# A change to a kernel

A Trainium2 kernel in raw Bass. Each change is traced through the code before it is run; then its result is given, and at the end why.

## The inputs

From the reference program:

~~~python
D_MODEL = 1024
BATCH = 1
SEQ = 256
DEPTH = 2
MEM_LEN = 256
POOL_WIDTH = D_MODEL // 2
POOL_GROUPS = 4
POOL_WINDOWS = (2, 4, 8, 16)
POOL_GROUP_IN = POOL_WIDTH // POOL_GROUPS
POOL_GROUP_OUT = D_MODEL // POOL_GROUPS
CONV_WIDTH = D_MODEL // 2
CONV_KERNEL = 31
IN_COLS = POOL_WIDTH + 2 * CONV_WIDTH + 2 * D_MODEL
N_XHEADS = 4
XHEAD_DIM = D_MODEL // N_XHEADS
D_FF = 2816
N_EXPERTS = 8
TOP_K = 2
N_DENSE = (DEPTH + 1) // 2
N_MOE = DEPTH // 2
EPS = 1e-6
kernel_name = "hybrid_pool_conformer_xattn_moe_trunk"
_drawn_inputs = setup_inputs
def setup_inputs(seed: int = 0) -> dict:
    key = jax.random.key(seed)
    ks = iter(jax.random.split(key, 32))
    f32 = jnp.float32
    def w(shape, fan_in):
        return jax.random.normal(next(ks), shape, f32) * (fan_in ** -0.5)
    def gain(shape):
        return 1.0 + 0.01 * jax.random.normal(next(ks), shape, f32)
    def bias(shape):
        return 0.01 * jax.random.normal(next(ks), shape, f32)
    return {
        "x": jax.random.normal(next(ks), (BATCH, SEQ, D_MODEL), f32),
        "mem": jax.random.normal(next(ks), (BATCH, MEM_LEN, D_MODEL), f32),
        "g_mix": gain((DEPTH, D_MODEL)),
        "w_in": w((DEPTH, D_MODEL, IN_COLS), D_MODEL),
        "w_pool": w((DEPTH, POOL_GROUPS, POOL_GROUP_IN, POOL_GROUP_OUT), POOL_GROUP_IN),
        "pool_scale": 1.0 + 0.02 * jax.random.normal(next(ks), (DEPTH, D_MODEL), f32),
        "w_dw": w((DEPTH, CONV_KERNEL, 1, CONV_WIDTH), CONV_KERNEL),
        "b_dw": bias((DEPTH, CONV_WIDTH)),
        "conv_ln_g": gain((DEPTH, CONV_WIDTH)),
        "conv_ln_b": bias((DEPTH, CONV_WIDTH)),
        "w_conv_out": w((DEPTH, CONV_WIDTH, D_MODEL), CONV_WIDTH),
        "w_mix_out": w((DEPTH, D_MODEL, D_MODEL), D_MODEL),
        "g_xattn": gain((DEPTH, D_MODEL)),
        "g_mem": gain((DEPTH, D_MODEL)),
        "w_xq": w((DEPTH, D_MODEL, D_MODEL), D_MODEL),
        "w_xkv": w((DEPTH, D_MODEL, 2 * D_MODEL), D_MODEL),
        "w_xo": w((DEPTH, D_MODEL, D_MODEL), D_MODEL),
        "g_ffn": gain((DEPTH, D_MODEL)),
        "w_ffn_gu": w((N_DENSE, D_MODEL, 2 * D_FF), D_MODEL),
        "w_ffn_down": w((N_DENSE, D_FF, D_MODEL), D_FF),
        "w_router": w((N_MOE, D_MODEL, N_EXPERTS), D_MODEL),
        "b_router": bias((N_MOE, N_EXPERTS)),
        "w_moe_gu": w((N_MOE, N_EXPERTS, D_MODEL, 2 * D_FF), D_MODEL),
        "w_moe_down": w((N_MOE, N_EXPERTS, D_FF, D_MODEL), D_FF),
        "g_final": gain((D_MODEL,)),
    }
def setup_inputs(seed=0):
    import zlib
    import numpy as np
    out = dict(_drawn_inputs(seed))
    spreads = {}
    factors = {'g_mix': 3.067,
     'conv_ln_g': 6.317,
     'conv_ln_b': 4.026,
     'g_xattn': 8.0,
     'g_mem': 8.0,
     'g_final': 185.002,
     'g_ffn': 8.0,
     'b_router': 64.0}
    for name, (base, spread) in spreads.items():
        noise = np.random.default_rng([zlib.crc32(name.encode()), seed]).standard_normal(out[name].shape)
        drawn = base * np.exp(spread * noise) if base else spread * noise
        out[name] = jnp.asarray(drawn.astype(out[name].dtype))
    for name, factor in factors.items():
        out[name] = (out[name] * factor).astype(out[name].dtype)
    return out
~~~

## The kernel

This version passes the check below. Parts that the changes do not touch are left out, as marked.

~~~python
from contextlib import ExitStack
import concourse.bass as bass
from concourse import mybir
F32 = mybir.dt.float32
F32R = mybir.dt.float32r
I32 = mybir.dt.int32
ALU = mybir.AluOpType
ACT = mybir.ActivationFunctionType
X_AXIS = mybir.AxisListType.X
P = 128
EPS = 1e-6
UNIT = 2048
RING_A = 4
# ... lines 14 to 17 left out
        self.used = [0] * 8
        self.of = {}
        self.before = {}
        self.last = [None] * 8
    def add(self, label, bank):
        self.used[bank] += 1
        assert label not in self.of, label
        self.of[label] = (bank, self.used[bank])
        self.before[label], self.last[bank] = self.last[bank], label
def stream_plan(depth, n_blocks):
    units = []
    for L in range(depth):
# ... lines 30 to 49 left out
def trunk(nc, x, mem, g_mix, w_in, w_pool, pool_scale, w_dw, b_dw, conv_ln_g, conv_ln_b, w_conv_out,
          w_mix_out, g_xattn, g_mem, w_xq, w_xkv, w_xo, g_ffn, w_ffn_gu, w_ffn_down, w_router,
          b_router, w_moe_gu, w_moe_down, g_final, out):
    DEPTH, D = g_mix.shape
    S = x.shape[1]
    KC = D // P
    NT = S // P
# ... lines 57 to 64 left out
    FF = w_ffn_down.shape[1]
    FB = 256
    NB = FF // FB
    NE = w_moe_gu.shape[1]
# ... lines 69 to 71 left out
    NA = len(units)
# ... lines 73 to 76 left out
    plan = BankPlan()
    plan.add(("vec",), 0)
    def norm_id(kind, L):
        return {"mix": (0, 4), "mem": (1, 1), "xattn": (2, 5), "ffn": (3, 6), "final": (7, 7)}[kind][L]
    def plan_norm(kind, L, at=(4, 5, 6, 7), pieces=range(4)):
# ... lines 82 to 85 left out
    for (kind, L, j) in units:
        if kind in ("a", "b"):
# ... lines 88 to 100 left out
        elif kind in ("mix", "xo") and j % 2 == 0:
# ... lines 102 to 117 left out
        if (kind, j) in (("mix", 2), ("q", 0)):
# ... lines 119 to 121 left out
        if (kind, L, j) in (("xo", 1, 3), ("gu", 0, 0)):
# ... lines 123 to 131 left out
        if kind == "gu" and j % 2 == 1:
            plan.add(("hT", L, j // 2), 2)
            if j == 1:
                for t in range(NT):
                    for n in range(2):
                        plan.add(("ffn", L, n, t), 4 + 2 * n + t)
# ... lines 138 to 150 stand in the diff
        per.add(("gu", b), b % 2)
        if b == 1:
            per.add(("PT",), 7)
        if b:
            per.add(("hT", b - 1), 2)
        if b == 1:
# ... lines 157 to 164 stand in the diff
    raw_use, slot_uses = [], [0] * RING_M
    for n in range(NA):
        slot_uses[n % RING_A] += 1
# ... lines 168 to 170 left out
    with ExitStack() as ctx:
        def sb(name, shape, dt=F32):
            return ctx.enter_context(nc.sbuf_tensor(name, shape, dt))
        def sem(name):
            return ctx.enter_context(nc.semaphore(name))
        bank = [ctx.enter_context(nc.psum_tensor(f"bank{b}", [P, 512], F32)) for b in range(8)]
        bank_full = [sem(f"bank_full{b}") for b in range(8)]
# ... lines 178 to 211 left out
        xs = sb("xs", [P, NT, D])
        xn = sb("xn", [P, NT, D])
        XH = sb("XH", [P, KC, S], F32R)
        XL = sb("XL", [P, KC, S], F32R)
        MH = sb("MH", [P, KC * S], F32R)
        ML = sb("ML", [P, KC * S], F32R)
        mTh = MH[:, :].rearrange("p (c s) -> p c s", s=S)
        mTl = ML[:, :].rearrange("p (c s) -> p c s", s=S)
        xnh = MH[:, :].rearrange("p (t d) -> p t d", t=NT)
        xnl = ML[:, :].rearrange("p (t d) -> p t d", t=NT)
        SH = sb("SH", [P, CC, S], F32R)
        SL = sb("SL", [P, CC, S], F32R)
        yh = SH[:, :, :].rearrange("p (n a) s -> p n (a s)", n=2)
        yl = SL[:, :, :].rearrange("p (n a) s -> p n (a s)", n=2)
# ... lines 226 to 231 stand in the diff
        PMr = hTh[:, 1, :].rearrange("p (t s) -> p t s", t=NT)
        PT = hTl[:, 1, :]
        ident = sb("ident", [P, P])
        upper = sb("upper", [P, P])
        ones = sb("ones", [P, P])
        iota = sb("iota", [P, P])
# ... lines 238 to 243 left out
        rs = sb("rs", [P, 8, NT])
        wr = sb("wr", [P, KC, NE])
        wrh = sb("wrh", [P, KC, NE], F32R)
        wrl = sb("wrl", [P, KC, NE], F32R)
        brow = sb("brow", [1, NE])
        bias = sb("bias", [P, NE])
        lgT = sb("lgT", [NE, S])
        rq = sb("rq", [P, NT])
        unused = sb("unused", [P, 4])
        lg = sb("lg", [P, 12, NT, NE])
        m12 = sb("m12", [P, 8, NT])
        slotT = sb("slotT", [P, NT, 2 * NE + 1])
        combT = sb("combT", [P, NT, 2 * NE])
        cur = sb("cur", [P, 2, NT])
        cnts = sb("cnts", [P, 4])
        n_it = sb("n_it", [1, 1], I32)
# ... lines 260 to 275 left out
        mem_in_s, rows_in, router_in, grow_in, gfin_in = (sem(n) for n in (
            "mem_landed", "rows_in", "router_in", "grow_in", "gfin_in"))
        c_id0, c_id, c_one, c_iota, c_cnt0, c_cnt, c_pad, vec_ready = (sem(n) for n in (
# ... lines 279 to 281 left out
        sq_done, var_ready, rstd_ready, xn_ready, ht_hi, ht_lo = (sem(n) for n in (
# ... lines 283 to 290 left out
        zc_ready, z_ready, z_hi, z_lo, x_add, kT_ready, v_ready, qT_ready = (sem(n) for n in (
# ... lines 292 to 294 left out
        silu_done, h_ready, hT_hi, hT_lo = (sem(n) for n in ("silu_done", "h_ready", "hT_hi", "hT_lo"))
        tab_ready, xnh_ready, xnl_ready, wr_hi, wr_lo, route, ex_ready, sel_ready = (sem(n) for n in (
            "table_ready", "xnh_ready", "xnl_ready", "wr_hi", "wr_lo", "route", "ex_ready", "sel_ready"))
        zero_ready, rq_ready, lgT_ready = sem("zero_ready"), sem("rq_ready"), sem("lgT_ready")
# ... lines 299 to 305 stand in the diff
            return bank_full[b], k
        def mfull(label, it):
            b, k = per.of[label]
            return bank_full[b], it * per.used[b] + (base[b] + k)
        def bk(label):
            return bank[(plan.of.get(label) or per.of.get(label))[0]]
# ... lines 312 to 330 left out
        for (kind, j) in moe:
# ... lines 332 to 344 left out
        XN = {("mix", 0): 0, ("mem", 0): 1, ("mix", 1): 2, ("ffn", 1): 3}
        def xadd(L, stage, i):
            return 12 * L + {"mix": 0, "xo": 4, "ffn": 8}[stage] + i + 1
        def read(label):
            kind, *r = label
            if kind == "vec":
                return vec_ready, 1
            if kind == "norm":
                N, b = r
# ... lines 354 to 361 stand in the diff
            if kind in ("mix", "xo", "ffn"):
                return x_add, xadd(L, kind, 2 * r[1] + r[2] if kind != "ffn" else 2 * r[2] + r[1])
            return {
# ... lines 365 to 381 left out
        def mread(label, back, it):
            kind, *r = label
            s, n, k = {
                "gu": lambda b: (h_ready, NB, 2 * NB + b + 1),
# ... lines 386 to 392 stand in the diff
        def wsrc(kind, L, j):
            if kind in ("a", "b", "pin", "gate"):
                c0 = {"pin": 0, "a": CW, "b": 2 * CW, "gate": 3 * CW}[kind] + j * 256
# ... lines 396 to 413 left out
        def wdst(kind, slot):
# ... lines 415 to 419 left out
            if kind == "gu":
                return r.rearrange("p (k s f) -> p k s f", k=4, s=2)
# ... lines 422 to 427 stand in the diff
        @block.sync
        def _(sp):
            for t in range(NT):
                sp.dma_start(xs[:, t, :], x[0].rearrange("(t p) d -> p t d", p=P)[:, t]).then_inc(x_in[t], 16)
# ... lines 432 to 440 left out
            for n, (kind, L, j) in enumerate(units):
                if n >= RING_A:
                    sp.wait_ge(lo_ready, n - RING_A + 1)
                dst, src = wdst(kind, n % RING_A), wsrc(kind, L, j)
# ... lines 445 to 449 left out
            def load_expert_unit(e, i):
# ... lines 451 to 453 left out
                if kind == "gu":
                    w = w_moe_gu[0].rearrange("e (k p) (s f) -> e p k s f", p=P, s=2)
                    k0, f0 = 4 * (j % 2), (j // 2) * FB
                    for h in range(2):
                        src = w[bass.ds(e, 1), :, k0:k0 + 4, h, f0:f0 + FB].rearrange("o p k f -> (o p) k f")
                        sp.dma_start(dst[:, :, h, :], src).then_inc(raw_landed[s], 16)
                else:
                    w = w_moe_down[0].rearrange("e (b k p) n -> e b p k n", k=2, p=P)
                    src = w[bass.ds(e, 1), j].rearrange("o p k n -> (o p) k n")
# ... lines 463 to 490 left out
        for n, (kind, L, j) in enumerate(units):
# ... lines 492 to 495 left out
        for i, (kind, j) in enumerate(moe):
# ... lines 497 to 499 left out
        def _(pool):
            g = nc.gpsimd
            g.memset(ident[:, :], 0.0).then_inc(c_id0, 1)
            g.memset(upper[:, :], 1.0).then_inc(c_id0, 1)
            g.memset(ones[:, :], 1.0).then_inc(c_one, 1)
            pool.wait_ge(c_id0, 2)
            g.affine_select(out=ident[:, :], in_=ident[:, :], compare_op=ALU.not_equal, fill=1.0, base=0,
# ... lines 507 to 513 stand in the diff
            g.memset(cu[:, :, 0:PAD], 0.0).then_inc(c_pad, 1)
            g.memset(pu[:, :, 0:PPAD], 0.0).then_inc(c_pad, 1)
            pool.wait_ge(c_cnt0, 1)
            for c, w in enumerate(WINDOWS):
                g.tensor_scalar(m16[:, c, :], m16[:, c, :], float(w), None, ALU.min).then_inc(c_cnt0, 1)
# ... lines 519 to 561 left out
        def _(act):
# ... lines 563 to 581 left out
            def norm_hi(kind, L, pieces=range(4)):
                N = norm_id(kind, L)
# ... lines 584 to 609 left out
            for n, (kind, L, j) in enumerate(units):
# ... lines 611 to 637 left out
                if (kind, L, j) in (("b", 0, 1), ("gu", 0, 5)):
                    ML = 0 if kind == "b" else 1
# ... lines 640 to 689 left out
                if (kind, j) == ("q", 3):
                    act.wait_ge(rq_ready, L + 1)
                    for b in range(4):
                        act.wait_ge(nmx_ready, 4 * L + b + 1)
                        for h in range(2):
                            i = 2 * b + h
                            a.activation(prob[:, i, :], bk(("score", L, b))[:, h * S:h * S + S], ACT.Exp,
# ... lines 697 to 703 stand in the diff
                    v_copies(L, 1)
                    for h in range(NH):
                        act.wait_ge(*full(("pT", L, h)))
                        a.activation(pT[:, 2 * h:2 * h + 2, :],
                                     bk(("pT", L, h))[:, :].rearrange("p (c s) -> p c s", c=2),
                                     ACT.Copy).then_inc(pT_ready, 1)
                    for h in range(NH):
                        act.wait_ge(*full(("pv", L, h)))
                        a.activation(XH[:, 2 * h:2 * h + 2, :],
                                     bk(("pv", L, h))[:, :].rearrange("p (c s) -> p c s", c=2),
                                     ACT.Copy).then_inc(o_hi, 1)
# ... lines 715 to 724 stand in the diff
                        act.wait_ge(*full(("gu", L, j // 2, t)))
                        if j > 1:
                            act.wait_ge(h_ready, 2 * (j // 2))
                        a.activation(sg[:, t, :], bk(("gu", L, j // 2, t))[:, 0:FB], ACT.Silu,
                                     scale=rs[:, norm_id("ffn", 0), t:t + 1]).then_inc(silu_done, 1)
                    if j == 1:
                        act.wait_ge(*full(("hT", L, 0)))
                        a.activation(hTh[:, :, :], bk(("hT", L, 0))[:, :].rearrange("p (c s) -> p c s", c=2),
                                     ACT.Copy).then_inc(hT_hi, 1)
                if kind == "down" and j < NB - 1:
                    act.wait_ge(*full(("hT", L, j + 1)))
                    a.activation(hTh[:, :, :], bk(("hT", L, j + 1))[:, :].rearrange("p (c s) -> p c s", c=2),
                                 ACT.Copy).then_inc(hT_hi, 1)
                if kind == "down" and j == NB - 1:
# ... lines 739 to 756 stand in the diff
                act.wait_ge(tab_ready, it + 1)
                a.activation(cnts[:, 3:4], cnts[:, 2:3], ACT.Silu).then_inc(tab_ready, 1)
# ... lines 759 to 767 left out
                for i, (kind, j) in enumerate(moe):
# ... lines 769 to 772 left out
                    if kind == "gu" and j == 3:
                        act.wait_ge(*mfull(("PT",), it))
                        a.activation(PT, bank[7][:, 0:S], ACT.Copy).then_inc(PT_ready, 1)
                    if kind == "gu" and j % 2 == 1:
                        act.wait_ge(*mfull(("gu", b), it))
                        act.wait_ge(h_ready, it * NB + (2 * NB + b))
                        a.activation(sg[:, 0, :], bank[b % 2][:, 0:FB], ACT.Silu).then_inc(silu_done, 1)
                    if kind == "gu" and j == 2 * 8 + 1:
                        act.wait_ge(PM_ready, it + 2)
# ... lines 782 to 797 stand in the diff
            v = nc.vector
            dve.wait_ge(c_cnt0, 1 + CC)
            v.reciprocal(icnt[:, :, :], m16[:, :, :]).then_inc(c_cnt, 1)
            def lo(n):
                dve.wait_ge(hi_ready, n + 1)
                s = raw[n % RING_A] if n < NA else raw[(n - NA) % RING_M]
                w = width(n)
                v.tensor_tensor(WL[:, n % HL, 0:w], s[:, 0:w], WH[:, n % HL, 0:w].bitcast(F32),
                                ALU.subtract).then_inc(lo_ready, 1)
# ... lines 807 to 815 left out
            def norm_lo(kind, L, pieces=range(4)):
                N = norm_id(kind, L)
                for b in pieces:
                    dve.wait_ge(ht_hi, 4 * N + b + 1)
                    ps = bk(("norm", N, b))[:, :].rearrange("p (c s) -> p c s", c=2)
                    for c in range(2):
                        k = 2 * b + c
                        ins = v.scalar_tensor_tensor(XL[:, k, :], ps[:, c, :], gcol(kind, L, k),
# ... lines 824 to 826 left out
            def conv_taps(L, count):
                for _ in range(count):
# ... lines 829 to 839 left out
                    else:
                        dve.wait_ge(conv_step, conv_n[0] - 1)
                        v.scalar_tensor_tensor(acc[:, c, :], cu[:, c, k:k + S], tap(L, k, c), acc[:, c, :],
                                               ALU.mult, ALU.add).then_inc(conv_step, 1)
                    conv_n[0] += 1
            def add_x(L, stage, kind, halves):
                for m in halves:
                    for t in range(NT):
                        label = (kind, L, m, t)
# ... lines 849 to 854 stand in the diff
            v.tensor_copy(bias[:, :], bank[0][:, 504:504 + NE]).then_inc(c_cnt, 1)
            v.tensor_copy(vec[:, VROWS:], bank[0][:, P:P + DEPTH * TAPS * CC]).then_inc(vec_ready, 1)
# ... lines 857 to 861 left out
            for n, (kind, L, j) in enumerate(units):
# ... lines 863 to 881 left out
                if (kind, L, j) in (("pin", 0, 0), ("gu", 0, 5)):
                    ML = 0 if kind == "pin" else 1
# ... lines 884 to 939 left out
                if (kind, j) == ("q", 1):
                    N = norm_id("xattn", L)
# ... lines 942 to 963 left out
                if (kind, j) == ("v", 3):
                    for h in range(NH):
                        dve.wait_ge(o_hi, 4 * L + h + 1)
                        v.tensor_tensor(XL[:, 2 * h:2 * h + 2, :],
                                        bk(("pv", L, h))[:, :].rearrange("p (c s) -> p c s", c=2),
                                        XH[:, 2 * h:2 * h + 2, :].bitcast(F32), ALU.subtract).then_inc(o_lo, 1)
                if kind == "xo" and j % 2:
                    add_x(L, "xo", "xo", (j // 2,))
                if (kind, j) == ("xo", 2):
# ... lines 973 to 978 stand in the diff
                    norm_lo("ffn", L, (2, 3))
                    norm_var(norm_id("ffn", L))
# ... lines 981 to 994 stand in the diff
                        dve.wait_ge(silu_done, 2 * b + t + 1)
                        if b:
                            dve.wait_ge(hT_hi, b)
                        v.scalar_tensor_tensor(hh[:, t, :], bank[t][:, FB:2 * FB],
                                               rs[:, norm_id("ffn", 0), t:t + 1], sg[:, t, :], ALU.mult,
                                               ALU.mult).then_inc(h_ready, 1)
# ... lines 1001 to 1017 left out
            rt = [0]
            def link(ins):
                rt[0] += 1
                ins.then_inc(route, 1)
# ... lines 1022 to 1054 stand in the diff
            link(v.tensor_tensor(m12[:, 7, :], m12[:, 3, :], m12[:, 6, :], ALU.mult))
            link(v.tensor_tensor(COM, F1, wide(6), ALU.mult))
# ... lines 1057 to 1094 stand in the diff
            with dve.Fori(0, n) as it:
                def lo_m(i):
                    dve.wait_ge(hi_ready, it * NM + (NA + i + 1))
                    v.tensor_tensor(WL[:, (NA + i) % HL, :], raw[(i % NM) % RING_M],
                                    WH[:, (NA + i) % HL, :].bitcast(F32), ALU.subtract).then_inc(lo_ready, 1)
# ... lines 1100 to 1103 left out
                for i, (kind, j) in enumerate(moe):
# ... lines 1105 to 1107 left out
                        hT_lo_m(b - 1)
                    if kind == "gu" and j % 2 == 1:
                        dve.wait_ge(silu_done, it * NB + (2 * NB + b + 1))
# ... lines 1111 to 1134 stand in the diff
                            xv = xs[:, t, m * 512:m * 512 + 512]
                            v.scalar_tensor_tensor(xv, bank[SC_BANK[r]][:, :], cur[:, 1, t:t + 1], xv,
                                                   ALU.mult, ALU.add).then_inc(x_add, 1)
# ... lines 1138 to 1150 stand in the diff
            def claim(label):
                if plan.before[label]:
                    pe.wait_ge(*read(plan.before[label]))
                return bank[plan.of[label][0]]
            def done(ins, label):
                ins.then_inc(bank_full[plan.of[label][0]], 1)
# ... lines 1157 to 1163 left out
            def to_feature_major(kind, L, src, ready, pieces=range(4)):
                for b in pieces:
                    label = ("norm", norm_id(kind, L), b)
                    ps = claim(label)
                    for c in range(2):
                        for t in range(NT):
                            pe.wait_ge(*ready(t))
                            k = 2 * b + c
                            ins = te.transpose(ps[:, c * S + t * P:c * S + t * P + P],
                                               src[:, t, k * P:k * P + P], ident[:, :])
                    done(ins, label)
# ... lines 1175 to 1182 stand in the diff
            ps = claim(("vec",))
            te.transpose(ps[:, 0:VROWS], rows[0:VROWS, 0, :], ident[0:VROWS, 0:VROWS])
            R = TAPS * CC
# ... lines 1186 to 1361 left out
            N = norm_id("ffn", 1)
            ps = claim(("logitsT",))
            def logits_T(chunks):
                for k in chunks:
                    pe.wait_ge(ht_lo, 4 * N + k // 2 + 1)
                    ins = mm3(ps[0:NE, 0:S], wrh[:, k, :], wrl[:, k, :], XH[:, k, :], XL[:, k, :], k == 0,
                              k == KC - 1)
                return ins
# ... lines 1370 to 1380 stand in the diff
            for t in range(NT):
                ins = te.transpose(ps[:, t * NE:t * NE + NE], lgT[:, t * P:t * P + P], ident[0:NE, 0:NE])
            done(ins, ("logits",))
            pe.wait_ge(sel_ready, 5)
            sel = lg[:, 6]
            ps = claim(("rank",))
            te.matmul(ps[:, 0:NE], upper[:, :], sel[:, 0, :], start=True, stop=True)
            te.matmul(ps[:, NE:2 * NE], ones[:, :], sel[:, 0, :], start=True, stop=False)
            done(te.matmul(ps[:, NE:2 * NE], upper[:, :], sel[:, 1, :], start=False, stop=True), ("rank",))
# ... lines 1390 to 1409 stand in the diff
                def claim_m(label):
                    prev = per.before[label]
                    back = prev is None
                    pe.wait_ge(*mread(prev or per.last[per.of[label][0]], back, it))
                    return bank[per.of[label][0]]
                def done_m(ins, label):
                    ins.then_inc(bank_full[per.of[label][0]], 1)
                def hT_m(b):
                    pe.wait_ge(h_ready, it * NB + (2 * NB + b + 1))
                    ps = claim_m(("hT", b))
                    for c in range(2):
                        ins = te.transpose(ps[:, c * P:c * P + P], hh[:, 0, c * P:c * P + P], ident[:, :])
# ... lines 1422 to 1428 stand in the diff
                    wh, wl = WH[:, (NA + i) % HL, :], WL[:, (NA + i) % HL, :]
                    if kind == "gu":
                        b = j // 2
# ... lines 1432 to 1461 left out
                    if kind == "gu" and j % 2 == 0 and j:
                        hT_m(j // 2 - 1)
# ... lines 1464 to 1473 stand in the diff
                    pe.wait_ge(y_lo, it * 2 + (2 + m + 1))
                    ps = claim_m(("scatter", r))
# ... lines 1476 to 1487 stand in the diff
def kernel(**inputs):
    import numpy as np
# ... lines 1490 to 1501 left out
~~~

## The check

Each version is built for the chip and then run in the instruction-level simulator with its race detector on. The run must end, and the outputs must be finite and agree with the reference within bounds. A version can fail by a data race, a semaphore race, a deadlock, NaN or inf, wrong values, a read of memory that it has not written, or a refusal by the build. The simulator fills memory that was never written with NaN and refuses most reads of bytes that still belong to an earlier tile. The race detector takes semaphore waits and drains, with what follows from them, as order. Queue order serves between TensorE's matmuls and transposes, except in the row-tile case below; on another engine it does not order a compute instruction's write after an earlier compute instruction's read, whatever the distance. It also counts as data races, when nothing orders them, two engines on one PSUM bank and 32-partition quadrant, reads included; two matmuls from different row tiles of one tiling mode into one bank and quadrant; and two Pool instructions in which different Q7 cores both read or both write the same 16 partitions, the cores being counted from each operand's start partition. A wait on an engine's compute instruction covers its earlier compute instructions. Most reads of SBUF or PSUM bytes last written under another tensor's name are refused, padding included.

## Change 1, to the kernel above

~~~diff
--- before.py
+++ after.py
@@ -138,13 +138,12 @@
         if kind == "down" and j == NB - 1:
             plan_norm("mix", 1)
     plan.add(("logitsT",), 0)
-    for n in range(2):
-        plan.add(("gb", n), (1, 4)[n])
     plan.add(("logits",), 5)
     plan.add(("rank",), 2)
     plan.add(("count",), 3)
-    for b in range(2):
-        plan.add(("gather", b), 5 + b)
+    GATHER_BANK = (5, 6, 0, 1)
+    for b in range(4):
+        plan.add(("gather", b), GATHER_BANK[b])
     base = list(plan.used)
     per = BankPlan()
     for b in range(NB):
@@ -157,8 +156,8 @@
             per.add(("y", 0), 3)
             per.add(("y", 1), 4)
     per.add(("hT", NB - 1), 2)
-    per.add(("gather", 0), 5)
-    per.add(("gather", 1), 6)
+    for b in range(4):
+        per.add(("gather", b), GATHER_BANK[b])
     SC_BANK = (7, 2, 5, 6)
     for r in range(4):
         per.add(("scatter", r), SC_BANK[r])
@@ -226,6 +225,7 @@
         sh = sb("sh", [P, 4, FB])
         sg = sh[:, 0:2, :]
         hh = sh[:, 2:4, :]
+        gain_rows = sh[:, :, :].rearrange("p a b -> p (a b)")
         PM = sh[:, 3, :].rearrange("p (t s) -> p t s", t=NT)
         hTh = sb("hTh", [P, 2, S], F32R)
         hTl = sb("hTl", [P, 2, S], F32R)
@@ -299,7 +299,7 @@
         nit_ready, cur_ready, PM_ready, PMr_ready, PT_ready, g_hi, g_lo, y_hi, y_lo, out_ready, stored = (
             sem(n) for n in ("nit_ready", "cur_ready", "PM_ready", "PMr_ready", "PT_ready", "gather_hi",
                              "gather_lo", "y_hi", "y_lo", "out_ready", "stored"))
-        ROUTE_RANK, ROUTE_COUNT = 17, 22
+        ROUTE_DIFF, ROUTE_RANK, ROUTE_COUNT = 10, 13, 16
         POOL_STEPS = 2 + 5 * CC
         def full(label):
             b, k = plan.of[label]
@@ -354,8 +354,8 @@
                 return (ht_hi if N == norm_id("mem", 0) else ht_lo), 4 * N + b + 1
             if kind == "logitsT":
                 return lgT_ready, 1
-            if kind in ("gb", "logits", "rank", "count", "gather"):
-                return {"gb": (xn_ready, 2 * XN["ffn", 1] + 2), "logits": (sel_ready, 4),
+            if kind in ("logits", "rank", "count", "gather"):
+                return {"logits": (sel_ready, 4),
                         "rank": (route, ROUTE_RANK), "count": (route, ROUTE_COUNT),
                         "gather": (g_lo, r[0] + 1 if r else 0)}[kind]
             L = r[0]
@@ -386,7 +386,7 @@
                 "hT": lambda b: (hT_lo, NB, NB + b + 1),
                 "PT": lambda: (PT_ready, 1, 1),
                 "y": lambda m: (y_lo, 2, 2 + m + 1),
-                "gather": lambda b: (g_lo, 2, 2 + b + 1),
+                "gather": lambda b: (g_lo, 4, 4 + b + 1),
                 "scatter": lambda q: (x_add, 4, xadd(1, "ffn", q)),
             }[kind](*r)
             return s, it * n + (k - n * back)
@@ -422,6 +422,8 @@
             if kind == "down":
                 return r.rearrange("p (k n) -> p k n", k=2)
             return r.rearrange("p (k n) -> p k n", k=4)
+        def gathered(b):
+            return bank[GATHER_BANK[b]][:, :].rearrange("p (c s) -> p c s", c=2)[:, :, 0:P]
         def width(n):
             return 1024 if n < NA and units[n][0] == "wpool" else UNIT
         block = ctx.enter_context(nc.Block())
@@ -507,7 +509,7 @@
                             pattern=[[-1, P]], channel_multiplier=1).then_inc(c_id, 1)
             g.affine_select(out=upper[:, :], in_=upper[:, :], compare_op=ALU.is_gt, fill=0.0, base=0,
                             pattern=[[1, P]], channel_multiplier=-1).then_inc(c_id, 1)
-            g.iota(iota[:, :], pattern=[[1, P]], base=0, channel_multiplier=0,
+            g.iota(iota[:, :], pattern=[[1, P]], base=1, channel_multiplier=0,
                    allow_small_or_imprecise_dtypes=True).then_inc(c_iota, 1)
             g.iota(m16[:, :, :], pattern=[[0, CC], [1, PPAD]], base=1, channel_multiplier=0,
                    allow_small_or_imprecise_dtypes=True).then_inc(c_cnt0, 1)
@@ -697,7 +699,7 @@
                                          bias=smx[:, 1, i:i + 1], scale=rq[:, b // 2:b // 2 + 1],
                                          accum_out=smx[:, 2, i:i + 1]).then_inc(p_exp, 1)
                 if (kind, L, j) == ("xo", 1, 0):
-                    act.dma_start(sh[0:1, :, :].rearrange("p a b -> p (a b)"), g_ffn[1:2, :]).then_inc(grow_in, 16)
+                    act.dma_start(gain_rows, g_ffn[1:2, :].to_broadcast([P, D])).then_inc(grow_in, 16)
                     act.wait_ge(router_in, 16)
                     a.activation(wrh[:, :, :], wr[:, :, :], ACT.Copy).then_inc(wr_hi, 1)
                 if (kind, j) == ("v", 3):
@@ -715,10 +717,16 @@
                 if (kind, L, j) == ("xo", 1, 3):
                     act.wait_ge(*full(("logitsT",)))
                     a.activation(lgT[:, :], bk(("logitsT",))[0:NE, 0:S], ACT.Copy).then_inc(lgT_ready, 1)
-                    for t in range(NT):
+                    def xn_hi(t):
                         act.wait_ge(xn_ready, 2 * XN["ffn", 1] + t + 1)
                         a.activation(xnh[:, t], xn[:, t], ACT.Copy).then_inc(xnh_ready, 1)
+                    xn_hi(0)
                     hi(NA + 1)
+                    act.wait_ge(route, ROUTE_DIFF)
+                    a.activation(m12[:, 3, :], m12[:, 2, :], ACT.Exp).then_inc(ex_ready, 1)
+                    act.wait_ge(zero_ready, 1)
+                    a.activation(cnts[:, 3:4], cnts[:, 2:3], ACT.Silu).then_inc(tab_ready, 1)
+                    xn_hi(1)
                 if kind == "gu" and j % 2 == 1:
                     act.wait_ge(rstd_ready, norm_id("ffn", 0) + 1)
                     for t in range(NT):
@@ -739,18 +747,11 @@
                     squares(norm_id("mix", 1), xs, BY_TILE,
                             lambda i, t: (x_add, xadd(0, "ffn", 2 * t + i % 2)))
                     norm_hi("mix", 1)
-            act.wait_ge(route, 7)
-            a.activation(m12[:, 3, :], m12[:, 2, :], ACT.Exp).then_inc(ex_ready, 1)
-            act.wait_ge(PM_ready, 1)
-            a.activation(PMr, PM, ACT.Copy).then_inc(PMr_ready, 1)
             def gather_hi(banks, at_full):
                 for b in banks:
                     act.wait_ge(*at_full(b))
-                    a.activation(XH[:, 4 * b:4 * b + 4, 0:P],
-                                 bank[5 + b][:, :].rearrange("p (c s) -> p c s", c=4), ACT.Copy).then_inc(g_hi, 1)
-            gather_hi((0, 1), lambda b: full(("gather", b)))
-            act.wait_ge(zero_ready, 1)
-            a.activation(cnts[:, 3:4], cnts[:, 2:3], ACT.Silu).then_inc(tab_ready, 1)
+                    a.activation(XH[:, 2 * b:2 * b + 2, 0:P], gathered(b), ACT.Copy).then_inc(g_hi, 1)
+            gather_hi(range(4), lambda b: full(("gather", b)))
             act.wait_ge(nit_ready, 1)
             n = act.value_load(n_it[0:1, 0:1], min_val=NE, max_val=2 * NE)
             with act.Fori(0, n) as it:
@@ -782,16 +783,16 @@
                         a.activation(PMr, PM, ACT.Copy).then_inc(PMr_ready, 1)
                     if kind == "down" and j == NB - 2:
                         hT_hi_m(NB - 1)
-                        gather_hi((0,), lambda b: mfull(("gather", b), it))
+                        gather_hi((0, 1), lambda b: mfull(("gather", b), it))
                     if kind == "down" and j == NB - 1:
                         for m in range(2):
                             act.wait_ge(*mfull(("y", m), it))
                             a.activation(yh[:, m, :], bank[3 + m][:, :], ACT.Copy).then_inc(y_hi, 1)
-                        gather_hi((1,), lambda b: mfull(("gather", b), it))
+                        gather_hi((2, 3), lambda b: mfull(("gather", b), it))
             act.wait_ge(h_ready, n * NB + 2 * NB)
             act.wait_ge(PM_ready, n + 1)
-            act.dma_start(sh[0:1, :, :].rearrange("p a b -> p (a b)"),
-                          g_final.rearrange("(o d) -> o d", o=1)).then_inc(gfin_in, 16)
+            act.dma_start(gain_rows, g_final.rearrange("(o d) -> o d", o=1).to_broadcast([P, D])
+                          ).then_inc(gfin_in, 16)
             squares(norm_id("final", 0), xs, BY_HALF, lambda i, t: (x_add, n * 4 + xadd(1, "ffn", i - 4)))
         @block.vector
         def _(dve):
@@ -849,6 +850,7 @@
                         dve.wait_ge(*full(label))
                         v.tensor_tensor(xs[:, t, m * 512:m * 512 + 512], xs[:, t, m * 512:m * 512 + 512],
                                         bk(label)[:, :], ALU.add).then_inc(x_add, 1)
+            LOG, F1, L2, F2, SEL, COM, TMP, PRI, SC = (lg[:, i] for i in range(9))
             norm_scale(norm_id("mix", 0), xs)
             dve.wait_ge(*full(("vec",)))
             v.tensor_copy(vec[:, 0:VROWS], bank[0][:, 0:VROWS]).then_inc(c_cnt, 1)
@@ -973,6 +975,11 @@
                     norm_lo("ffn", L, (0, 1))
                 if (kind, L, j) == ("xo", 1, 2):
                     dve.wait_ge(wr_hi, 1)
+                    dve.wait_ge(c_iota, 1)
+                    for t in range(NT):
+                        v.tensor_scalar(PRI[:, t, :], iota[:, 0:NE], -1.0, float(NE + 1), ALU.mult,
+                                        ALU.add).then_inc(sel_ready, 1)
+                    v.memset(cnts[:, 2:3], 0.0).then_inc(zero_ready, 1)
                     v.tensor_tensor(wrl[:, :, :], wr[:, :, :], wrh[:, :, :].bitcast(F32),
                                     ALU.subtract).then_inc(wr_lo, 1)
                 if (kind, L, j) in (("xo", 1, 3), ("gu", 0, 0)):
@@ -981,14 +988,11 @@
                 if (kind, L, j) == ("xo", 1, 3):
                     N = norm_id("ffn", 1)
                     dve.wait_ge(rstd_ready, N + 1)
-                    for m in range(2):
-                        dve.wait_ge(*full(("gb", m)))
-                    for t in range(NT):
-                        for m in range(2):
-                            ins = v.scalar_tensor_tensor(xn[:, t, m * 512:m * 512 + 512],
-                                                         xs[:, t, m * 512:m * 512 + 512], rs[:, N, t:t + 1],
-                                                         bk(("gb", m))[:, :], ALU.mult, ALU.mult)
-                        ins.then_inc(xn_ready, 1)
+                    dve.wait_ge(grow_in, 16)
+                    def xn_with_gain(t):
+                        v.scalar_tensor_tensor(xn[:, t, :], xs[:, t, :], rs[:, N, t:t + 1], gain_rows, ALU.mult,
+                                               ALU.mult).then_inc(xn_ready, 1)
+                    xn_with_gain(0)
                 if kind == "gu" and j % 2 == 1:
                     b = j // 2
                     for t in range(NT):
@@ -1022,33 +1026,66 @@
                 dve.wait_ge(route, rt[0])
             def wide(c):
                 return m12[:, c, :].unsqueeze(2).to_broadcast([P, NT, NE])
-            LOG, EQ, SC, F1, L2, F2, SEL, COM, RNK, TMP, PRI = (lg[:, i] for i in range(11))
-            dve.wait_ge(c_iota, 1)
-            for t in range(NT):
-                v.tensor_scalar(PRI[:, t, :], iota[:, 0:NE], -1.0, float(NE), ALU.mult,
-                                ALU.add).then_inc(sel_ready, 1)
             dve.wait_ge(*full(("logits",)))
             for t in range(NT):
                 v.scalar_tensor_tensor(LOG[:, t, :], bk(("logits",))[:, t * NE:t * NE + NE],
                                        rs[:, norm_id("ffn", 1), t:t + 1], bias[:, :], ALU.mult,
                                        ALU.add).then_inc(sel_ready, 1)
             dve.wait_ge(sel_ready, 4)
-            v.tensor_reduce(m12[:, 0, :], LOG, X_AXIS, ALU.max).then_inc(cur_ready, 1)
-            dve.wait_ge(cur_ready, 1)
-            v.tensor_tensor(EQ, LOG, wide(0), ALU.is_equal).then_inc(cur_ready, 1)
-            dve.wait_ge(cur_ready, 2)
-            v.tensor_tensor(SC, EQ, PRI, ALU.mult).then_inc(cur_ready, 1)
-            dve.wait_ge(cur_ready, 3)
+            def priorities(src, m):
+                for t in range(NT):
+                    v.scalar_tensor_tensor(SC[:, t, :], src[:, t, :], m12[:, m, t:t + 1], PRI[:, t, :],
+                                           ALU.is_equal, ALU.mult).then_inc(route, 1)
+                rt[0] += NT
+            link(v.tensor_reduce(m12[:, 0, :], LOG, X_AXIS, ALU.max))
+            priorities(LOG, 0)
+            dve.wait_ge(route, rt[0])
             link(v.tensor_reduce(m12[:, 4, :], SC, X_AXIS, ALU.max))
             link(v.tensor_tensor(F1, SC, wide(4), ALU.is_equal))
             link(v.scalar_tensor_tensor(L2, F1, -3.0e38, LOG, ALU.mult, ALU.add))
             link(v.tensor_reduce(m12[:, 1, :], L2, X_AXIS, ALU.max))
-            link(v.tensor_tensor(EQ, L2, wide(1), ALU.is_equal))
-            link(v.tensor_tensor(SC, EQ, PRI, ALU.mult))
-            link(v.tensor_tensor(m12[:, 2, :], m12[:, 1, :], m12[:, 0, :], ALU.subtract))
+            priorities(L2, 1)
+            v.tensor_tensor(m12[:, 2, :], m12[:, 1, :], m12[:, 0, :], ALU.subtract).then_inc(route, 1)
+            dve.wait_ge(route, rt[0])
+            rt[0] += 1
+            assert rt[0] == ROUTE_DIFF
             link(v.tensor_reduce(m12[:, 5, :], SC, X_AXIS, ALU.max))
             link(v.tensor_tensor(F2, SC, wide(5), ALU.is_equal))
             v.tensor_tensor(SEL, F1, F2, ALU.add).then_inc(sel_ready, 1)
+            xn_with_gain(1)
+            dve.wait_ge(*full(("rank",)))
+            link(v.scalar_tensor_tensor(slotT[:, :, 0:NE],
+                                        bk(("rank",))[:, 0:NT * NE].rearrange("p (t e) -> p t e", t=NT), 1.0,
+                                        SEL, ALU.add, ALU.mult))
+            assert rt[0] == ROUTE_RANK
+            for t in range(NT):
+                ins = v.tensor_scalar(PMr[:, t, :], iota[:, :], slotT[:, t, 0:1], None, ALU.is_equal)
+            ins.then_inc(PMr_ready, 1)
+            for t in range(NT):
+                ins = v.tensor_scalar(PM[:, t, :], iota[:, :], slotT[:, t, 0:1], None, ALU.is_equal)
+            ins.then_inc(PM_ready, 1)
+            for t in range(NT):
+                dve.wait_ge(xnh_ready, t + 1)
+                v.tensor_tensor(xnl[:, t], xn[:, t], xnh[:, t].bitcast(F32),
+                                ALU.subtract).then_inc(xnl_ready, 1)
+            link(v.tensor_scalar(slotT[:, :, NE:2 * NE], slotT[:, :, 0:NE], -float(P), None, ALU.add))
+            link(v.memset(slotT[:, :, 2 * NE:2 * NE + 1], 0.0))
+            dve.wait_ge(*full(("count",)))
+            link(v.tensor_reduce(cnts[:, 0:1], bk(("count",))[:, 0:NE], X_AXIS, ALU.max))
+            assert rt[0] == ROUTE_COUNT
+            link(v.tensor_scalar(cnts[:, 1:2], cnts[:, 0:1], float(P), float(NE), ALU.is_gt, ALU.mult))
+            v.tensor_scalar(n_it[:, :], cnts[0:1, 1:2], float(NE), None, ALU.add).then_inc(nit_ready, 1)
+            lo(NA + 1)
+            def select():
+                for t in range(NT):
+                    ins = v.tensor_scalar(PM[:, t, :], iota[:, :], cur[:, 0, t:t + 1], None, ALU.is_equal)
+                ins.then_inc(PM_ready, 1)
+            def gather_lo(banks, want):
+                for b in banks:
+                    dve.wait_ge(g_hi, want(b))
+                    v.tensor_tensor(XL[:, 2 * b:2 * b + 2, 0:P], gathered(b),
+                                    XH[:, 2 * b:2 * b + 2, 0:P].bitcast(F32), ALU.subtract).then_inc(g_lo, 1)
+            gather_lo(range(4), lambda b: b + 1)
             dve.wait_ge(ex_ready, 1)
             link(v.tensor_scalar(m12[:, 6, :], m12[:, 3, :], 1.0, None, ALU.add))
             link(v.reciprocal(m12[:, 6, :], m12[:, 6, :]))
@@ -1057,38 +1094,7 @@
             link(v.tensor_tensor(TMP, F2, wide(7), ALU.mult))
             for c in range(2):
                 v.tensor_tensor(combT[:, :, c * NE:c * NE + NE], COM, TMP, ALU.add).then_inc(route, 1)
-            rt[0] += 2
-            dve.wait_ge(*full(("rank",)))
-            link(v.tensor_scalar(RNK, bk(("rank",))[:, 0:NT * NE].rearrange("p (t e) -> p t e", t=NT), 1.0, None, ALU.add))
-            link(v.tensor_tensor(RNK, RNK, SEL, ALU.mult))
-            link(v.tensor_scalar(slotT[:, :, 0:NE], RNK, -1.0, None, ALU.add))
-            link(v.tensor_scalar(slotT[:, :, NE:2 * NE], RNK, -1.0 - P, None, ALU.add))
-            link(v.memset(slotT[:, :, 2 * NE:2 * NE + 1], -1.0))
-            dve.wait_ge(*full(("count",)))
-            assert rt[0] == ROUTE_COUNT - 1
-            link(v.tensor_reduce(cnts[:, 0:1], bk(("count",))[:, 0:NE], X_AXIS, ALU.max))
-            link(v.tensor_scalar(cnts[:, 1:2], cnts[:, 0:1], float(P), float(NE), ALU.is_gt, ALU.mult))
-            v.tensor_scalar(n_it[:, :], cnts[0:1, 1:2], float(NE), None, ALU.add).then_inc(nit_ready, 1)
-            def select(it, k):
-                for t in range(NT):
-                    ins = v.tensor_scalar(PM[:, t, :], iota[:, :], cur[:, 0, t:t + 1], None, ALU.is_equal)
-                ins.then_inc(PM_ready, 1)
-            for t in range(NT):
-                dve.wait_ge(xnh_ready, t + 1)
-                v.tensor_tensor(xnl[:, t], xn[:, t], xnh[:, t].bitcast(F32),
-                                ALU.subtract).then_inc(xnl_ready, 1)
-            v.tensor_copy(cur[:, 0, :], slotT[:, :, 0]).then_inc(cur_ready, 1)
-            dve.wait_ge(cur_ready, 4)
-            select(0, 0)
-            v.memset(cnts[:, 2:3], 0.0).then_inc(zero_ready, 1)
-            lo(NA + 1)
-            def gather_lo(banks, want):
-                for b in banks:
-                    dve.wait_ge(g_hi, want(b))
-                    v.tensor_tensor(XL[:, 4 * b:4 * b + 4, 0:P],
-                                    bank[5 + b][:, :].rearrange("p (c s) -> p c s", c=4),
-                                    XH[:, 4 * b:4 * b + 4, 0:P].bitcast(F32), ALU.subtract).then_inc(g_lo, 1)
-            gather_lo((0, 1), lambda b: b + 1)
+            dve.wait_ge(route, rt[0] + 2)
             dve.sem_inc(y_lo, 2)
             dve.wait_ge(nit_ready, 1)
             n = dve.value_load(n_it[0:1, 0:1], min_val=NE, max_val=2 * NE)
@@ -1111,24 +1117,23 @@
                         v.tensor_tensor(hh[:, 0, :], sg[:, 0, :], bank[b % 2][:, FB:2 * FB],
                                         ALU.mult).then_inc(h_ready, 1)
                     if kind == "gu" and j == 2 * 4 + 1:
-                        dve.wait_ge(cur_ready, it * 2 + 4)
                         v.tensor_copy(cur[:, 0, :], slotT[:, :, bass.ds(it + 1, 1)].rearrange("p t o -> p (t o)")
                                       ).then_inc(cur_ready, 1)
                         v.tensor_copy(cur[:, 1, :], combT[:, :, bass.ds(it, 1)].rearrange("p t o -> p (t o)")
                                       ).then_inc(cur_ready, 1)
                     if kind == "gu" and j == 2 * 7 + 1:
-                        dve.wait_ge(cur_ready, it * 2 + 6)
+                        dve.wait_ge(cur_ready, it * 2 + 2)
                         dve.wait_ge(PT_ready, it + 1)
-                        select(it + 1, 0)
+                        select()
                     if kind == "down" and j == NB - 2:
                         hT_lo_m(NB - 1)
-                        gather_lo((0,), lambda b: it * 2 + (2 + b + 1))
+                        gather_lo((0, 1), lambda b: it * 4 + (4 + b + 1))
                     if kind == "down" and j == NB - 1:
                         for m in range(2):
                             dve.wait_ge(y_hi, it * 2 + (m + 1))
                             v.tensor_tensor(yl[:, m, :], bank[3 + m][:, :], yh[:, m, :].bitcast(F32),
                                             ALU.subtract).then_inc(y_lo, 1)
-                        gather_lo((1,), lambda b: it * 2 + (2 + b + 1))
+                        gather_lo((2, 3), lambda b: it * 4 + (4 + b + 1))
                         for r in range(4):
                             m, t = divmod(r, 2)
                             dve.wait_ge(*mfull(("scatter", r), it))
@@ -1138,13 +1143,10 @@
             N = norm_id("final", 0)
             norm_var(N)
             dve.wait_ge(rstd_ready, N + 1)
-            for m in range(2):
-                dve.wait_ge(bank_full[m], n * per.used[m] + (base[m] + 1))
+            dve.wait_ge(gfin_in, 16)
             for t in range(NT):
-                for m in range(2):
-                    ins = v.scalar_tensor_tensor(xn[:, t, m * 512:m * 512 + 512], xs[:, t, m * 512:m * 512 + 512],
-                                                 rs[:, N, t:t + 1], bank[m][:, :], ALU.mult, ALU.mult)
-                ins.then_inc(out_ready, 1)
+                v.scalar_tensor_tensor(xn[:, t, :], xs[:, t, :], rs[:, N, t:t + 1], gain_rows, ALU.mult,
+                                       ALU.mult).then_inc(out_ready, 1)
         @block.tensor
         def _(pe):
             te = nc.tensor
@@ -1175,8 +1177,17 @@
             def norm_T(kind, L):
                 to_feature_major(kind, L, xn, lambda t: (xn_ready, 2 * XN[kind, L] + t + 1))
             def x_T(kind, L, stage, m):
-                to_feature_major(kind, L, xs, lambda t: (x_add, xadd(L, stage, 2 * m + t)),
-                                 (2 * m, 2 * m + 1))
+                N, pieces = norm_id(kind, L), (2 * m, 2 * m + 1)
+                ps = {b: claim(("norm", N, b)) for b in pieces}
+                for t in range(NT):
+                    pe.wait_ge(x_add, xadd(L, stage, 2 * m + t))
+                    for b in pieces:
+                        for c in range(2):
+                            k = 2 * b + c
+                            ins = te.transpose(ps[b][:, c * S + t * P:c * S + t * P + P],
+                                               xs[:, t, k * P:k * P + P], ident[:, :])
+                        if t == NT - 1:
+                            done(ins, ("norm", N, b))
             pe.wait_ge(c_id, 2)
             pe.wait_ge(c_one, 1)
             pe.wait_ge(rows_in, 16 * (8 + DEPTH + 1))
@@ -1370,11 +1381,6 @@
             pe.wait_ge(wr_lo, 1)
             logits_T(range(4))
             x_T("ffn", 1, "xo", 1)
-            pe.wait_ge(grow_in, 16)
-            for m in range(2):
-                gb = claim(("gb", m))
-                done(te.matmul(gb[:, :], ones[0:1, :], sh[0:1, 2 * m:2 * m + 2, :].rearrange("p a b -> p (a b)"),
-                               start=True, stop=True), ("gb", m))
             done(logits_T(range(4, KC)), ("logitsT",))
             ps = claim(("logits",))
             pe.wait_ge(lgT_ready, 1)
@@ -1390,20 +1396,24 @@
             ps = claim(("count",))
             te.matmul(ps[:, 0:NE], ones[:, :], sel[:, 0, :], start=True, stop=False)
             done(te.matmul(ps[:, 0:NE], ones[:, :], sel[:, 1, :], start=False, stop=True), ("count",))
-            def gather(b):
-                for c in range(4):
-                    k = 4 * b + c
-                    o = bank[5 + b][:, c * P:c * P + P]
-                    for i, (t, src) in enumerate(((0, xnh), (0, xnl), (1, xnh), (1, xnl))):
-                        ins = te.matmul(o, src[:, t, k * P:k * P + P], PMr[:, t, :], start=(i == 0), stop=(i == 3))
-                ins.then_inc(bank_full[5 + b], 1)
-            pe.wait_ge(xnl_ready, NT)
+            def gather(b, first=False):
+                for c in range(2):
+                    k = 2 * b + c
+                    o = bank[GATHER_BANK[b]][:, c * 2 * P:c * 2 * P + 2 * P].rearrange("p (a s) -> p a s", a=2)
+                    for i, (src, t) in enumerate(((xnh, 0), (xnh, 1), (xnl, 0), (xnl, 1))):
+                        if first and b == 0 and c == 0 and i >= 2:
+                            pe.wait_ge(xnl_ready, t + 1)
+                        ins = te.matmul(o, src[:, t, k * P:k * P + P],
+                                        PMr[:, t, :].unsqueeze(1).to_broadcast([P, 2, P]), start=(i == 0),
+                                        stop=(i == 3))
+                ins.then_inc(bank_full[GATHER_BANK[b]], 1)
+            pe.wait_ge(xnh_ready, NT)
             pe.wait_ge(PMr_ready, 1)
-            for b in range(2):
+            for b in range(4):
                 claim(("gather", b))
-                gather(b)
+                gather(b, True)
             pe.wait_ge(nit_ready, 1)
-            for b in (0, 1, 2, 3, 4, 7):
+            for b in (2, 3, 4, 7):
                 pe.wait_ge(*read(plan.last[b]))
             n = pe.value_load(n_it[0:1, 0:1], min_val=NE, max_val=2 * NE)
             with pe.Fori(0, n) as it:
@@ -1422,7 +1432,7 @@
                     done_m(ins, ("hT", b))
                 for i, (kind, j) in enumerate(moe):
                     if kind == "gu" and j == 0:
-                        pe.wait_ge(g_lo, it * 2 + 2)
+                        pe.wait_ge(g_lo, it * 4 + 4)
                     if kind == "down":
                         pe.wait_ge(hT_lo, it * NB + (NB + j + 1))
                     pe.wait_ge(lo_ready, it * NM + (NA + i + 1))
@@ -1464,10 +1474,12 @@
                     if kind == "down" and j == NB - 2:
                         hT_m(NB - 1)
                         pe.wait_ge(PMr_ready, it + 2)
-                        claim_m(("gather", 0))
-                        gather(0)
-                claim_m(("gather", 1))
-                gather(1)
+                        for b in range(2):
+                            claim_m(("gather", b))
+                            gather(b)
+                for b in (2, 3):
+                    claim_m(("gather", b))
+                    gather(b)
                 pe.wait_ge(PT_ready, it + 1)
                 for r in range(4):
                     m, t = divmod(r, 2)
@@ -1476,12 +1488,6 @@
                     ts = slice(t * P, t * P + P)
                     te.matmul(ps[:, :], PT[:, ts], yh[:, m, :], start=True, stop=False)
                     done_m(te.matmul(ps[:, :], PT[:, ts], yl[:, m, :], start=False, stop=True), ("scatter", r))
-            pe.wait_ge(gfin_in, 16)
-            pe.wait_ge(h_ready, n * NB + 2 * NB)
-            for m in range(2):
-                te.matmul(bank[m][:, :], ones[0:1, :],
-                          sh[0:1, 2 * m:2 * m + 2, :].rearrange("p a b -> p (a b)"),
-                          start=True, stop=True).then_inc(bank_full[m], 1)
 _INS = ["x", "mem", "g_mix", "w_in", "w_pool", "pool_scale", "w_dw", "b_dw", "conv_ln_g", "conv_ln_b",
         "w_conv_out", "w_mix_out", "g_xattn", "g_mem", "w_xq", "w_xkv", "w_xo", "g_ffn", "w_ffn_gu",
         "w_ffn_down", "w_router", "b_router", "w_moe_gu", "w_moe_down", "g_final"]
~~~

### Trace

1. Hunks in order.
- Plan: `gb` goes; four gathers use `GATHER_BANK = (5, 6, 0, 1)` in `plan` and `per`.
- `gain_rows` is a [P, 1024] view of `sh`.
- `ROUTE_DIFF, ROUTE_RANK, ROUTE_COUNT = 10, 13, 16`; `read` and `mread` follow, `g_lo` now counting 4 per trip.
- `gathered(b)` views half of each of two 256-column chunks.
- `iota` base becomes 1.
- ACT: broadcast gain DMAs; `xn_hi`, with Exp and the Silu warm-up moved earlier; `PMr` copy removed; four gather copies.
- DVE: names of the `lg` planes, early `PRI` and `cnts` memset, gain multiply from SBUF, rewritten routing, `cur_ready` counts, final multiply.
- PE: `x_T` reordered, gb matmuls removed, gather with N = 256, boundary waits `(2, 3, 4, 7)`, final gain matmuls removed.

2. Route counts. `link` increments and waits. Max: 1. `priorities(LOG, 0)`: 3. m12[4]: 4, F1: 5, L2: 6, m12[1]: 7. `priorities(L2, 1)`: 9. The subtract makes 10 and `assert rt[0] == ROUTE_DIFF` holds. m12[5]: 11, F2: 12, slotT: 13 = ROUTE_RANK. Shifted slots 14, memset 15, count reduce 16 = ROUTE_COUNT. The wait for 9 sits after three DVE increments, but these come from one engine in order, so the second `SC` write is what meets it. Closed.

3. Slot values. `slotT` is (rank+1)*SEL, 0 when not selected. `iota` holds 1..128, so 0 never matches. The second pass subtracts 128, giving -128 for unselected tokens and at most 0 for the first 128 selected. The end column 0.0 matches nothing. PRI: `-iota + 9` gives 8..1, as before. Arithmetic closes.

4. Gain rows. Does the 128-partition DMA collide with `PM = sh[:, 3]`? DVE reads `gain_rows` in `xn_with_gain(1)`, then links `slotT` with a wait on its own `route` 13. That wait covers the earlier read before `PM` is written. ACT's first loop write of `sg` follows full(gather), which follows `PMr_ready`, a still later DVE instruction. The final DMA follows `h_ready` and `PM_ready` at n+1, and the final read follows `gfin_in` 16. A broadcast DRAM source is legal, since the Trainium skill's DMA page allows a source to repeat. Closed.

5. Gather banks. Trip 0: `gu` 0 in bank 0 has no predecessor, so it takes `per.last[0]` = gather 2: `g_lo` >= 0*4 + (7-4) = 3. The initial four gathers give 4. Trip 1 asks for 7 out of 8. gather 2 follows `gu` 10 (bank 0) and gather 3 follows `gu` 9 (bank 1), both through `h_ready`. Scatter 2 in bank 5 waits for `g_lo` it*4+5. `gathered` picks columns 0:128 and 256:384, matching `o` at c*256. Each output has 256 columns, 1 KiB of the 2 KiB bank. The c=1 start clears bits but not data (the skill's PSUM page), and c=0 is finished by then. DVE's `want` values, b+1 and it*4+4+b+1, agree with ACT's `g_hi` increments. Closed.

6. `cur`. With the setup increments removed, trip 0 reaches 2 and `dve.wait_ge(cur_ready, it * 2 + 2)` waits for 2; trip 1 waits for 4. Can the write of `cur[:, 1]` at j=9 overtake the scatter's read of the previous trip? DVE waits `silu_done` for b=4; ACT's Silu for b=4 waited on `h_ready` of b=3, a DVE instruction after that scatter. Closed. `combT` is covered by `dve.wait_ge(route, rt[0] + 2)`.

7. `x_T` now claims both pieces first and writes them tile by tile. Each `done` is on the last transpose into its bank. The body of `plan_norm` is in lines left out (82 to 85). The default `(4, 5, 6, 7)` gives the two pieces different banks, so no piece waits for its partner there.

8. ACT's moved waits. `route` 10 needs LOG, which needs `logits`, which needs `lgT_ready`; ACT raised that earlier. `zero_ready` comes at ("xo", 1, 2). `xn_hi(1)` follows `xn_with_gain(1)`, which waits for nothing from ACT after `ex_ready`. No cycle. `PMr_ready` 1 comes from DVE, and ACT's first increment follows `PM_ready` 2, so they are ordered.

9. The `lg` planes. Old list: `LOG, EQ, SC, F1, L2, F2, SEL, ...`, so SEL was plane 6. New list: `LOG, F1, L2, F2, SEL, COM, TMP, PRI, SC = (lg[:, i] for i in range(9))`: LOG 0, F1 1, L2 2, F2 3, SEL 4, COM 5, TMP 6, PRI 7, SC 8. Who else addresses `lg` by number? The tensor block, in printed lines between the hunks and untouched: `sel = lg[:, 6]`. Does plane 6 hold anything at that time?

10. PE waits `pe.wait_ge(sel_ready, 5)`: two from PRI, two from LOG, one from SEL into plane 4. Then `te.matmul(ps[:, 0:NE], upper[:, :], sel[:, 0, :], ...)` reads plane 6, now TMP. TMP's only printed write is `link(v.tensor_tensor(TMP, F2, wide(7), ALU.mult))`, after `gather_lo(range(4), ...)`. That needs the gathers, which need `PMr`, which needs full(rank), which is this very matmul. So the write always comes after the read. No printed line clears `lg`; the earlier DVE code names only planes 0, 1, 2, 3, 4, 7 and 8. The read is of unwritten SBUF on every schedule.

11. Consequence. Those bytes are the NaN fill. They would enter `rank` and `count`, then `slotT` and `n_it`. It is not a race, because the later TMP write is ordered through full(rank) and DVE's own waits.

12. Ranking. Steps 2 to 8 leave no other fault in the printed code. Step 10 is certain and met at the first rank matmul, before the expert loop starts. The expected failure is the read of never-written plane 6 of `lg`. If the simulator only notices the value, the same fault would be reported as NaN.

Verdict before the run: it reads memory that it has not written, or goes out of bounds (chance of passing: 3 in 100).

### Result

The version read memory that it had not written, or went out of bounds.

~~~text
RuntimeError: Attempt to read data for sbuf tensor lg (id: 39) accessed memory that's uninitialized
~~~

## Trying a fix

Steps 9 and 10 found this fault: the message's uninitialized sbuf tensor lg is plane 6, read through `sel = lg[:, 6]` after the new name list put SEL at plane 4. The repair must point the tensor block at plane 4, where the selection is now written.

~~~diff
--- before.py
+++ after.py
@@ -1389,5 +1389,5 @@
             done(ins, ("logits",))
             pe.wait_ge(sel_ready, 5)
-            sel = lg[:, 6]
+            sel = lg[:, 4]
             ps = claim(("rank",))
             te.matmul(ps[:, 0:NE], upper[:, :], sel[:, 0, :], start=True, stop=True)
~~~

`sel_ready` 5 is raised by the write of SEL into plane 4, so the rank and count matmuls read written, ordered bytes. SEL is never rewritten afterwards. No count or space changes. The remaining risk is a fault that the early stop hid: the order of the gain row reads, the new gather banks, the moved waits, or rounding in the routing and the gathers. Chance of passing: 85 in 100.

The patched version passed the check.

The pass confirms that the stale plane index was the only fault the check finds in this version; the patched version was not run on a chip. The patch cures it: the matmuls now read the bytes whose write `sel_ready` 5 announces. It adds no wait and gives up no part of the change. Reordering the DVE list so that SEL stands in plane 6 again would also do. The bare number still has to follow that list by hand.

## Why change 1 failed

The rule that decides the case is the check's refusal of a read of never-written memory. Before the change, the old name list put SEL in plane 6, so the bare index and `pe.wait_ge(sel_ready, 5)` spoke of the same bytes. The code settles that a chip would be harmed too (not run): rank and count would come from whatever plane 6 held, and would feed `slotT` and `n_it`.

The trace in hindsight. The verdict before the run was right. Steps 9 and 10 decided it, by numbering both lists and placing the TMP write behind the rank matmul, and both hold. Recounted: route reaches 10, 13 and 16 at the three asserts, `sel_ready` reaches 5, and the claim of bank 0 for `gu` 0 asks `g_lo` for 3 in trip 0 and 7 in trip 1. Step 7 rested in part on the left-out lines of `plan_norm`, and step 10's claim that nothing clears `lg` covered printed lines only; the message bears the latter out. The patched version keeps the `x_T`, gather and `cur_ready` edits, and the check found no fault in them.

To carry over. When a change reorders a tuple of names bound to planes of one tensor, search every engine's block for reads of that tensor by bare index, and check which plane each index now names and who writes it before the read.
